# A change to a kernel

A Trainium2 kernel in raw Bass. Each change is traced through the code before it is run; then its result is given, and at the end why.

## The inputs

From the reference program:

~~~python
D_MODEL = 1024
BATCH = 1
SEQ = 256
DEPTH = 2
N_META = 16
N_HEADS = 16
N_KV_HEADS = 4
HEAD_DIM = 64
GROUP = N_HEADS // N_KV_HEADS
WINDOW = 128
BLOCK = 128
ATTN_SCALE = 1.0 / math.sqrt(HEAD_DIM)
Q_DIM = N_HEADS * HEAD_DIM
KV_DIM = N_KV_HEADS * HEAD_DIM
QKV_DIM = Q_DIM + 2 * KV_DIM
NEG_INF = -1e30
NUM_BUCKETS = 32
MAX_EXACT = NUM_BUCKETS // 2
MAX_DISTANCE = 128
RWKV_HEAD = 64
RWKV_HEADS = D_MODEL // RWKV_HEAD
D_DECAY_LORA = 64
D_AAA_LORA = 64
D_GATE_LORA = 160
GN_EPS = 64e-5
D_FF = int(round(8 * D_MODEL / 3 / 256)) * 256
N_EXPERTS = 8
TOP_K = 2
D_FF_EXPERT = 7 * D_MODEL // 2
ALPHA = (2 * DEPTH) ** 0.25
BETA = (8 * DEPTH) ** -0.25
LN_EPS = 1e-5
N_ATTN = (DEPTH + 1) // 2
N_RWKV = DEPTH // 2
kernel_name = "hybrid_swa_sink_rwkv7_moe_deepnorm"
~~~

The reference program's inputs, by name, type and shape:

~~~text
x: float32 [1, 256, 1024]
meta_tokens: float32 [16, 1024]
rel_bias: float32 [32, 16]
ln_mix_g: float32 [2, 1024]
ln_mix_b: float32 [2, 1024]
ln_ffn_g: float32 [2, 1024]
ln_ffn_b: float32 [2, 1024]
attn_w_qkv: float32 [1, 1024, 1536]
attn_b_qkv: float32 [1, 1536]
attn_sinks: float32 [1, 16]
attn_w_o: float32 [1, 1024, 1024]
rwkv_mu: float32 [1, 6, 1024]
rwkv_w0: float32 [1, 1024]
rwkv_w1: float32 [1, 1024, 64]
rwkv_w2: float32 [1, 64, 1024]
rwkv_a0: float32 [1, 1024]
rwkv_a1: float32 [1, 1024, 64]
rwkv_a2: float32 [1, 64, 1024]
rwkv_g1: float32 [1, 1024, 160]
rwkv_g2: float32 [1, 160, 1024]
rwkv_k_k: float32 [1, 1024]
rwkv_k_a: float32 [1, 1024]
rwkv_r_k: float32 [1, 16, 64]
rwkv_w_rkv: float32 [1, 3, 1024, 1024]
rwkv_lnx_g: float32 [1, 1024]
rwkv_lnx_b: float32 [1, 1024]
rwkv_w_o: float32 [1, 1024, 1024]
ffn_w_gu: float32 [1, 1024, 5632]
ffn_w_down: float32 [1, 2816, 1024]
moe_router: float32 [1, 1024, 8]
moe_w_gu: float32 [1, 8, 1024, 7168]
moe_w_down: float32 [1, 8, 3584, 1024]
~~~

## The kernel

This version passes the check below. Parts that the changes do not touch are left out, as marked.

~~~python
from contextlib import ExitStack
import numpy as np
import concourse.bass as bass
from concourse import mybir
from concourse.alu_op_type import AluOpType as ALU
F32, I32 = mybir.dt.float32, mybir.dt.int32
F32R = mybir.dt.float32r
ACT = mybir.ActivationFunctionType
AX = mybir.AxisListType
P = 128
D = 1024
KC = D // P
N_META, SEQ = 16, 256
# ... lines 14 to 16 left out
D_FF, D_FFE, EXPERTS = 2816, 3584, 8
# ... lines 18 to 42 left out
CH = 64
N_CH = 1 + SEQ // CH
START = [0] + [N_META + CH * i for i in range(SEQ // CH)]
# ... lines 46 to 54 left out
def recurrence_order():
# ... lines 56 to 58 left out
    for c in range(N_CH):
        more = ["bk"] if c < N_CH - 1 else []
        parts["first", c] = (halves(["b_ra", "k_ra", "l_v"] + more, c),
# ... lines 62 to 72 left out
    order = [("first", 0)] + [("level", 0, i) for i in range(len(levels_of(0)))]
    for c in range(N_CH):
# ... lines 75 to 78 left out
        if c + 1 < N_CH:
            ahead = [("first", c + 1)] + [("level", c + 1, i) for i in range(len(levels_of(c + 1)))]
# ... lines 81 to 102 left out
QUADS = 4
PIECE = 448
GROUPS = D_FFE // (QUADS * PIECE)
KT = PIECE // 32
OUT_PIECE = D // QUADS
BIG = 2 * QUADS * PIECE
PH = KC // 2
BIG_GU = 2 * GROUPS * PH
BIG_EXPERT = BIG_GU + D_FFE * D // P // BIG
N_BIG = EXPERTS * BIG_EXPERT
BIG_SLOTS = 8
IN_RING = [2, 3, 0, 1]
IN_ARENA, IN_ROWS = 3, 1
CAP = 96
# ... lines 117 to 133 left out
BLK = 32
BLOCKS = CAP // BLK
MASKS = ["low2", "low2T", "upper_eq", "upper"] + [f"off{b}" for b in LEVELS] + ["eye64"]
def build(nc, A, OUT):
    ctx = ExitStack()
    with ctx:
        def sb(name, shape, dtype=F32):
            return ctx.enter_context(nc.sbuf_tensor(name, shape, dtype))
        def sem(name):
            return ctx.enter_context(nc.semaphore(name))
# ... lines 144 to 150 left out
        ones_d = sb("ones_d", [P, P])
        same_head = sb("same_head", [P, P])
# ... lines 153 to 163 left out
        PS = ctx.enter_context(nc.psum_tensor("PS", [P, 8, 512], F32))
# ... lines 165 to 251 left out
        hid_T = sb("hid_T", [P, GROUPS, BLOCKS, PIECE])
        hn_hi = sb("hn_hi", [P, TT, D], F32R)
        hn_lo = sb("hn_lo", [P, TT, D], F32R)
        ROWS_AT = KC * EXPERTS * CAP + GROUPS * BLOCKS * PIECE
# ... lines 256 to 266 left out
        hid = next_of(BLOCKS, PIECE)
# ... lines 268 to 273 left out
        before = next_of(EXPERTS, EXPERTS)
# ... lines 275 to 287 left out
        big = [ring_flat[:, BIG * i:BIG * (i + 1)] for i in IN_RING]
        big += [carve(BIG_AT + BIG * i, BIG) for i in range(IN_ARENA)] + [carve(ROWS_AT + BIG * i, BIG) for i in range(IN_ROWS)]
# ... lines 290 to 308 left out
        big_loaded = [sem(f"expert_slab_loaded{j}") for j in range(BIG_SLOTS)]
        big_used = sem("expert_slab_multiplied")
# ... lines 311 to 321 left out
        s_line_out = sem("bias_line_stored")
        s_bias = [sem(f"bias{t}_loaded") for t in range(len(Q_TILES))]
        s_ones = sem("ones_row_set")
        qkv_kept = sem("qkv_kept")
        sc_ps, sc_dve = sem("scores_in_psum"), sem("scores_dve_steps")
        sc_exp, sc_norm = sem("probs_exponentiated"), sem("probs_normalised")
        nrm = sem("norm_steps")
        pT_ps, pT_kept = sem("probs_T_in_psum"), sem("probs_T_kept")
        o_ps, o_kept, o_split = sem("attn_out_in_psum"), sem("attn_out_rounded"), sem("attn_out_split")
        scattered = sem("expert_out_scattered")
        zsum = [sem(f"residual{i}_added") for i in range(4)]
        z_front = [sem(f"residual{i}_six_tiles_summed") for i in range(3)]
        ln_pe = [sem(f"ln{i}_sums") for i in range(4)]
        ln_dve = [sem(f"ln{i}_vector_steps") for i in range(4)]
        ln_act = [sem(f"ln{i}_scalar_steps") for i in range(4)]
        mixed, xx_steps = sem("mixed"), sem("shift_steps")
        rkv_kept = sem("rkv_kept")
        l1_ps, l1_kept = sem("lora_in_psum"), sem("lora_kept")
        l2_ps, l2_kept, g_kept = sem("lora_out_in_psum"), sem("lora_wa_kept"), sem("lora_g_kept")
        r_kept = sem("r_times_decay_kept")
        rk_steps, rk_set = sem("receptance_times_key"), sem("bonus_terms_set")
        pads = sem("pads_cleared")
        pre_dve, pre_act, pre_pe = sem("prep_vector_steps"), sem("prep_scalar_steps"), sem("prep_sums")
        c_dve, c_pe = sem("chunk_vector_steps"), sem("chunk_products")
        c_act, c_pool = sem("chunk_scalar_steps"), sem("chunk_gpsimd_steps")
        gn_dve, gn_act, gn_pe = sem("gn_vector_steps"), sem("gn_scalar_steps"), sem("gn_sums")
        gn_pool = sem("gn_centered_gated")
# ... lines 349 to 362 stand in the diff
            sp.dma_start(rbias[0:33, :], A["rel_bias"]).then_inc(s_attn, 16)
            sp.dma_start(onehot[0:33, :], A["onehot"]).then_inc(s_attn, 16)
            sp.dma_start(h[:, 0:4, :], A["h0"][:, 0:4, :]).then_inc(s_h0, 16)
            sp.dma_start(h[:, 4:KC, :], A["h0"][:, 4:KC, :]).then_inc(s_h0_rest, 16)
            for i in range(4):
                sp.dma_start(quarter(ring[:, 0, :], i), quarter(A["slabs"][0, :, :], i))\
                  .then_inc(loaded[0] if i == 3 else first_part[i], 16)
            for j in range(1, SLOTS):
                if j == SL_WO:
                    for s in s_bias:
                        sp.wait_ge(s, 32)
                sp.dma_start(ring[:, j, :], A["slabs"][j, :, :]).then_inc(loaded[j], 16)
            def more_slabs(first, last, used):
                whole = -(-first // SLOTS), last // SLOTS
                for n in range(first, SLOTS * whole[0]):
                    sp.wait_ge(used, n - SLOTS + 1)
                    sp.dma_start(ring[:, n % SLOTS, :], A["slabs"][n, :, :]).then_inc(loaded[n % SLOTS], 16)
                with sp.Fori(*whole) as i:
                    for j in range(SLOTS):
                        sp.wait_ge(used, SLOTS * i + (j - SLOTS + 1))
                        sp.dma_start(ring[:, j:j + 1, :],
                                     A["slabs"][bass.ds(SLOTS * i + j, 1), :, :].rearrange("s p c -> p s c"))\
                          .then_inc(loaded[j], 16)
                for n in range(SLOTS * whole[1], last):
                    sp.wait_ge(used, n - SLOTS + 1)
                    sp.dma_start(ring[:, n % SLOTS, :], A["slabs"][n, :, :]).then_inc(loaded[n % SLOTS], 16)
            more_slabs(SLOTS, SL_MOE, slab_taken)
            def load_big(j, n):
                sp.dma_start(big[j].unsqueeze(1), A["moe"][bass.ds(n, 1), :, :].rearrange("s p c -> p s c"))\
                  .then_inc(big_loaded[j], 16)
# ... lines 393 to 396 left out
            for j in range(len(IN_RING), BIG_SLOTS - IN_ROWS):
                load_big(j, j)
            sp.wait_ge(x_ps, JOBS)
            for j in range(BIG_SLOTS - IN_ROWS, BIG_SLOTS):
                load_big(j, j)
            with sp.Fori(1, N_BIG // BIG_SLOTS) as i:
                for j in range(BIG_SLOTS):
                    sp.wait_ge(big_used, BIG_SLOTS * i + (j - BIG_SLOTS + 1))
                    load_big(j, BIG_SLOTS * i + j)
            sp.wait_ge(rt_dve, RT_FLAG)
            with sp.If(sp.value_load(flag[0:1, 0:1]) > 0):
                with sp.Fori(0, PASSES - 1) as i:
                    for j in range(BIG_SLOTS):
                        sp.wait_ge(big_used, N_BIG * i + (N_BIG + j - BIG_SLOTS + 1))
                        if j == BIG_SLOTS - IN_ROWS:
                            sp.wait_ge(x_ps, JOBS * i + 2 * JOBS)
                        load_big(j, j)
                    with sp.Fori(1, N_BIG // BIG_SLOTS) as c:
                        for j in range(BIG_SLOTS):
                            sp.wait_ge(big_used, N_BIG * i + BIG_SLOTS * c + (N_BIG + j - BIG_SLOTS + 1))
                            load_big(j, BIG_SLOTS * c + j)
# ... lines 418 to 422 left out
        def _(pool):
# ... lines 424 to 433 left out
            for t, (q0, qn, kn) in enumerate(Q_TILES):
                at = 1
                for s, k0, k1 in KEYS[t]:
                    src = bass.AP(tensor=scratch.tensor, offset=s * LINE + T - q0 - qn + k0,
                                  ap=[[1, qn], [2 * LINE, HEADS], [1, k1 - k0]])
                    pool.dma_start(bias_of(t)[0:qn, :, at:at + k1 - k0], src).then_inc(s_bias[t], 16)
                    at = at + k1 - k0
            pool.wait_ge(qkv_kept, KEPT_V)
            for tile, row, source, first, n in V_ROWS:
                rows = v_tail if source == 4 else vn[:, source, :]
                pool.dma_start(vn[row:row + n, tile, :], rows[first:first + n, :]).then_inc(s_vrows, 16)
            pool.dma_start(ones_d[:, :], A["squares"][:, P:2 * P]).then_inc(s_const, 16)
            pool.dma_start(same_head[:, :], A["squares"][:, 2 * P:3 * P]).then_inc(s_const, 16)
# ... lines 447 to 484 left out
            for part, c, *level in order:
# ... lines 486 to 489 left out
                if part == "first":
                    for g in range(2):
                        at = (slice(None), slice(4 * g, 4 * g + 4), slice(0, n))
                        pool.wait_ge(c_dve, DV["b_ra", c, 0, g])
                        pool.tensor_tensor(out=ttm[q][at], in0=ltm[q][at], in1=mask("low2T"), op=ALU.mult)\
                            .then_inc(c_pool, 1)
                    for g in range(2):
                        at = (slice(None), slice(4 * g, 4 * g + 4), slice(0, n))
                        pool.wait_ge(c_pool, PV["ttm0", c, 0, g])
                        pool.tensor_tensor(out=ttm[q][at], in0=ttm[q][at], in1=mask("eye64"), op=ALU.add)\
                            .then_inc(c_pool, 1)
                elif part == "level":
                    for g in range(2):
                        at = (slice(None), slice(4 * g, 4 * g + 4), slice(0, n))
                        if len(levels_done) >= 2:
                            pool.wait_ge(c_pe, PT[("u", *levels_done[-2], g)])
                        pool.tensor_tensor(out=otm[len(levels_done) % 2][at], in0=ltm[q][at],
                                           in1=mask(f"off{LEVELS[level[0]]}"), op=ALU.mult).then_inc(c_pool, 1)
                    levels_done.append((c, level[0]))
                elif part == "x" and c:
                    at = (slice(None), slice(None), slice(START[c], START[c] + n))
                    pool.tensor_tensor(out=z[at], in0=r_[at], in1=k_[at], op=ALU.mult).then_inc(rk_steps, 1)
                    pool.wait_ge(rk_steps, c)
                    pool.tensor_tensor(out=z[at], in0=z[at], in1=v_all("r_k", n), op=ALU.mult).then_inc(rk_set, 1)
# ... lines 514 to 524 left out
        def _(pe):
            def products(n, b, width, pieces, tokens_stay=False, before=None, whole=True):
                def mm(out, w, x, start, stop):
                    return pe.matmul(out, x, w, start=start, stop=stop) if tokens_stay else \
                        pe.matmul(out, w, x, start=start, stop=stop)
                if whole:
                    pe.wait_ge(hi_set, n + 1)
                for i, (c, hi, lo, out, start, stop) in enumerate(pieces):
                    if before is not None:
                        before(i)
                    w = w_hi[:, b, width * c:width * (c + 1)]
                    mm(out, w, hi, start, False)
                    last = mm(out, w, lo, False, False)
                last.then_inc(hi_free, 1)
                pe.wait_ge(slab_taken, n + 1)
                for c, hi, lo, out, start, stop in pieces:
                    last = mm(out, w_lo[:, b, width * c:width * (c + 1)], hi, False, stop)
                last.then_inc(slab_used, 1)
            def linear(base, outs, chunks, x_hi, x_lo, ready, kept=None, before_out=0, cols=slice(0, T)):
                for n in range(base, base + outs * chunks // TILES):
                    tiles = [(t, *divmod((n - base) * TILES + t, chunks)) for t in range(TILES)]
                    if n == base and chunks < TILES:
                        tiles.sort(key=lambda x: (x[2], x[1]))
                    def before(i):
                        _, m, k = tiles[i]
                        if k == 0 and m == 2 and base == SL_DN:
                            pe.wait_ge(gu_free, FT + 2)
                        if k == 0 and kept is not None and m + before_out >= 8:
                            pe.wait_ge(kept, m + before_out - 7)
                        if m == 0:
# ... lines 555 to 563 stand in the diff
                    pe.wait_ge(z_front[l], FRONT - 1)
                    mm = pe.matmul(PS[:, 0, cols], ones_d[:, :], sq[:, KC - 1, cols], start=True, stop=False)
                    if l == 0:
                        mm.then_inc(gu_free, 2)
                    for k in range(FRONT, KC):
                        pe.wait_ge(zsum[l], k + 1)
                        mm = pe.matmul(PS[:, 0, cols], ones_d[:, :], z[:, k, cols], start=False, stop=k == KC - 1)
                    mm.then_inc(ln_pe[l], 1)
                for k in range(KC):
                    pe.wait_ge(ln_act[l], k + 1)
                    mm = pe.matmul(PS[:, 1, cols], ones_d[:, :], sq[:, k, cols], start=k == 0, stop=k == KC - 1)
                mm.then_inc(ln_pe[l], 1)
                if l < 3:
                    keep_clock((16, 28, 13)[l])
            pe.wait_ge(s_attn, 32)
            for i in range(3):
                n = min(512, 2 * LINE - 512 * i)
                pe.matmul(PS[0:HEADS, i, 0:n], rbias[0:33, :], onehot[0:33, 512 * i:512 * i + n],
                          start=True, stop=True).then_inc(s_line_ps, 1)
            for i in range(3):
                pe.matmul(PS[:, 7, 0:256], onehot[0:33, 0:P], onehot[0:33, 0:256], start=True, stop=True)
            pe.wait_ge(s_line, 3)
            def before(t):
                if t < KC:
                    pe.wait_ge(h_split, t + 1)
                if t % 4 == 0:
                    pe.wait_ge(hi_set if t == 12 else first_hi, SL_K + 1 if t == 12 else t // 4 + 1)
# ... lines 591 to 629 left out
            def transposes(u):
# ... lines 631 to 635 left out
                for p in range(2):
                    for i, (_, n) in enumerate(parts):
                        at = qn * (len(parts) * p + i)
                        mm = pe.transpose(PS[0:n, 2 + u % 2, at:at + qn], pr[0:qn, u % 4, p, 1 + P * i:1 + P * i + n],
# ... lines 640 to 674 left out
            for u in range(len(UNITS)):
# ... lines 676 to 684 left out
                if s == 3:
# ... lines 686 to 690 left out
                    elif r == 4:
# ... lines 692 to 739 left out
            for i, (name, m) in enumerate(ITEMS):
                at = slice(P * m, P * (m + 1))
# ... lines 742 to 749 left out
                elif name == "w":
                    bank_free(i)
                    bank_free(i + 1)
                    for p in range(2):
                        pe.matmul(PS[:, (i + p) % 8, 0:T], w2a2[64 * p:64 * p + 64, at],
# ... lines 755 to 771 left out
            for i in range(3):
                for n in range(SL_RKV + 4 * i, SL_RKV + 4 * (i + 1)):
                    base = SL_RKV + 4 * i
                    def before(t):
                        m, k = divmod((n - base) * TILES + t, KC)
                        if k == 0:
                            if i == 0:
                                bank_free(len(ITEMS) + m)
                            elif i == 1:
                                pe.wait_ge(rkv_kept, m + 1)
                            elif m < 4:
                                pe.wait_ge(rkv_kept, 8 + m + 1)
                            elif m < 6:
# ... lines 785 to 811 left out
            def per_head(g, b, n_out, width, *pairs, col=0):
                for m in range(4 * g, 4 * g + 4):
                    at = col + CH * (m - 4 * g)
                    for i, (lhsT, rhs) in enumerate(pairs):
                        for p in range(2):
                            mm = pe.matmul(PS[64 * p:64 * p + n_out, b + g, at:at + width],
# ... lines 818 to 850 left out
            for part, c, *level in order:
                n, q = tokens_of(c), c % 2
                last = len(levels_of(c)) - 1
                if part == "first":
# ... lines 855 to 870 left out
                elif part == "level":
# ... lines 872 to 880 left out
                    for g in range(2):
# ... lines 882 to 884 left out
                        if i < last:
# ... lines 886 to 888 left out
                elif part == "x":
# ... lines 890 to 898 left out
                elif part == "sa":
                    for g in range(2):
                        dv(g, "xm", c)
                        dv(g, "t+", c, last)
                        per_head(g, 6, n, CH, (by_token(ttm[q], c, n), by_token(xm, c, CH)))
                elif part == "y":
# ... lines 905 to 913 left out
                elif part[:-1] == "bonus":
                    i = int(part[-1])
                    pe.wait_ge(rk_set, N_CH - 1)
                    for g in range(2):
                        if i:
                            dv(0, "bonus", c, 0)
                        else:
                            dv(g, "t+", c, last)
                    for m in range(4):
                        mm = pe.matmul(PS[:, m, TEXT], same_head[:, :], z[:, 4 * i + m, TEXT], start=True, stop=True)
# ... lines 924 to 963 left out
            def gather(o):
                def rows_of(j, rows, first):
                    half, k = divmod(j, KC)
                    for t in range(TT):
                        mm = pe.matmul(PS[:, X_BANK[j % 8], 0:HALF], rows[:, t, P * k:P * k + P],
                                       pick[:, t, 4 * half:4 * half + 4, :].rearrange("p e c -> p (e c)"),
                                       start=first and t == 0, stop=not first and t == TT - 1)
# ... lines 971 to 985 left out
                    rows_of(j, hn_hi, True)
                    rows_of(j, hn_lo, False).then_inc(x_ps, 1)
            def gates_of_slots(o):
                pe.wait_ge(rt_dve, RT_GATES)
                for e in range(EXPERTS):
                    for t in range(TT):
                        mm = pe.matmul(PS[0:CAP, 4, 2 * EXPERTS * e:2 * EXPERTS * (e + 1)], pick[:, t, e, :],
                                       gates_hl[:, t, :, :].rearrange("p i e -> p (i e)"), start=t == 0, stop=t == TT - 1)
                mm.then_inc(slots_ps, 1)
            def slots_to_tokens(o):
                pe.wait_ge(slots_kept, o + 1)
                for e in range(EXPERTS):
                    for t in range(TT):
                        mm = pe.transpose(PS[0:CAP, 4 + e // 2, TOKENS * (e % 2) + P * t:TOKENS * (e % 2) + P * (t + 1)],
                                          pick[:, t, e, :].bitcast(F32), eye[:, :])
                mm.then_inc(put_ps, 1)
            def scatter(q, e, part):
                pe.wait_ge(yn_split, 2 * q + (part + 1))
                bank = 4 + 2 * part
                for m in range(4 * part, 4 * part + 4):
                    out = PS[:, bank + m % 4 // 2, TOKENS * (m % 2):TOKENS * (m % 2 + 1)]
                    pe.matmul(out, yn_hi[0:CAP, P * m:P * m + P], put[0:CAP, e, :], start=True, stop=False)
                    mm = pe.matmul(out, yn_lo[0:CAP, P * m:P * m + P], put[0:CAP, e, :], start=False, stop=True)
                mm.then_inc(scattered, 1)
            def sums_of_last_norm(added):
                for k in range(KC):
                    pe.wait_ge(zsum[3], added + k // 2 + 1)
# ... lines 1013 to 1020 stand in the diff
                def quad(j):
                    return slice(BLK * j, BLK * (j + 1))
                def gate_or_up(i, w):
                    phase, bank = i // PH, 3 * (i // PH % 2)
                    if i == PH:
                        if e:
                            pe.wait_ge(zsum[3], 4 * q - 1)
                        else:
                            pe.wait_ge(put_kept, 2 * o + 2)
                    if i % PH == 0 and phase == 2:
                        pe.wait_ge(gate_used, GROUPS * q + 1)
                    if i % PH == 0 and phase == 3:
                        pe.wait_ge(rows_set, GROUPS * q + 1)
                    for c in range(2):
                        k = 2 * (i % PH) + c
                        mm = pieces(lambda j, b: PS[quad(j), bank + b, 0:PIECE],
                                    lambda b: x_all[:, k, CAP * e + BLK * b:CAP * e + BLK * (b + 1)],
# ... lines 1038 to 1045 stand in the diff
                        t, j = divmod(first + x, QUADS)
                        tiles.setdefault(t, []).append((j, w[:, OUT_PIECE * x:OUT_PIECE * (x + 1)]))
                    for t, parts in tiles.items():
# ... lines 1049 to 1062 stand in the diff
                    if e == 0:
                        if i == BIG_SLOTS_AT:
                            gates_of_slots(o)
                        if i == BIG_PUT:
                            slots_to_tokens(o)
# ... lines 1068 to 1073 stand in the diff
            scatter(EXPERTS - 1, EXPERTS - 1, 0)
            scatter(EXPERTS - 1, EXPERTS - 1, 1)
            sums_of_last_norm(4 * EXPERTS - 3).then_inc(ln_pe[3], 1)
            with pe.If(pe.value_load(flag[0:1, 0:1]) > 0):
                with pe.Fori(1, PASSES) as i:
                    tokens_to_rows(0)
                    tokens_to_rows(1)
                    pe.wait_ge(zsum[3], 4 * EXPERTS * i + 1)
                    gather(i)
                    for e in range(EXPERTS):
                        expert(i, EXPERTS * i + e, e)
                    scatter(EXPERTS * i + (EXPERTS - 1), EXPERTS - 1, 0)
                    scatter(EXPERTS * i + (EXPERTS - 1), EXPERTS - 1, 1)
                sums_of_last_norm(4 * EXPERTS * PASSES - 3).then_inc(summed_again, 1)
            layer_norm(3)
        @block.scalar
        def _(act):
            def round_slab(n):
                act.wait_ge(loaded[n % SLOTS], 16 * (n // SLOTS + 1))
                if n >= 2:
                    act.wait_ge(hi_free, n - 1)
                    act.wait_ge(slab_taken, n - 1)
                act.activation(w_hi[:, n % 2, :], ring[:, n % SLOTS, :], ACT.Copy).then_inc(hi_set, 1)
            def round_quarter(n, i):
                if i == 0:
                    act.wait_ge(loaded[n % SLOTS], 16 * (n // SLOTS + 1))
                    act.wait_ge(hi_free, n - 1)
                    act.wait_ge(slab_taken, n - 1)
                act.activation(quarter(w_hi[:, n % 2, :], i), quarter(ring[:, n % SLOTS, :], i), ACT.Copy)\
# ... lines 1103 to 1120 left out
            for k in range(KC):
                if k == 4:
                    act.wait_ge(s_h0_rest, 16)
                act.activation(sq_r[:, k, :], h[:, k, :], ACT.Copy).then_inc(h_hi_set, 1)
            for i in range(4):
                act.wait_ge(loaded[0] if i == 3 else first_part[i], 16)
                act.activation(quarter(w_hi[:, 0, :], i), quarter(ring[:, 0, :], i), ACT.Copy)\
# ... lines 1128 to 1136 left out
            act.activation(kx_last[:, :, 0:17], kx[:, :, 0:17], ACT.Copy).then_inc(qkv_kept, 1)
            act.activation(kx_last[:, :, 17:KN_MAX], kx[:, :, 65:T + 1], ACT.Copy).then_inc(qkv_kept, 1)
            round_slab(SL_Q + 1)
            act.wait_ge(slab_used, SL_V + 1)
            for t in range(3):
                n = min(P, T - P * t)
                act.activation(vn[0:n, t, :] if t < 2 else v_tail[0:n, :], PS[0:n, 2 + t, 0:256], ACT.Copy)\
# ... lines 1144 to 1156 left out
            def keep_out(w):
# ... lines 1158 to 1160 left out
                act.activation(o_hi[:, m:m + 2, q0:q0 + qn],
                               PS[:, 4 + w % 2, 0:2 * qn].rearrange("p (m q) -> p m q", m=2), ACT.Copy).then_inc(o_kept, 1)
            def keep_transposed(u):
# ... lines 1164 to 1167 left out
                for i, (_, n) in enumerate(parts):
                    a = act.activation(prT[0:n, u // 2 % 2, :, i, m % 2, 0:qn], src[0:n, :, i, ::-1], ACT.Copy)
# ... lines 1170 to 1191 left out
            def round_hidden(f):
                act.wait_ge(gu_free, f + 3)
                act.activation(dh_hi[:, f, :], dh[:, f % 2, :], ACT.Copy).then_inc(dense_hi, 1)
# ... lines 1195 to 1206 left out
            def round_mix(i, ks):
                for k in ks:
                    act.wait_ge(mixed, 24 + 8 * i + k + 1)
                    act.activation(mix_hi[i][:, k, :], mix[i][:, k, :], ACT.Copy).then_inc(mix_hi_set, 1)
# ... lines 1211 to 1215 left out
            act.activation(hidden[64:128, 0, :], PS[64:128, 4, 0:T], ACT.Copy).then_inc(l1_kept, 1)
# ... lines 1217 to 1224 left out
            for j in range(12):
# ... lines 1226 to 1228 left out
                if j < 8:
                    act.wait_ge(slab_used, n + 1)
                    for m in (2 * j % 8, 2 * j % 8 + 1):
                        act.activation((v_, k_)[j // 4][:, m, :], PS[:, m, 0:T], ACT.Copy).then_inc(rkv_kept, 1)
# ... lines 1233 to 1248 left out
                if j == 7:
                    for k in range(KC):
                        a = act.activation(kk[:, k, :], k_[:, k, :], ACT.Copy, scale=v_of("k_k", k))
# ... lines 1252 to 1257 left out
            for part, c, *level in order:
                n, q = tokens_of(c), c % 2
                i = level[0] if level else 0
                at = {"x": 4, "sa": 6, "y": 4, "level": 0, "first": 2}.get(part)
                name = {"x": "x", "sa": "sa", "y": "y", "level": "u", "first": "bk"}.get(part)
                if at is None or part == "first" and c == N_CH - 1:
# ... lines 1264 to 1267 left out
                for g in range(2):
                    heads = slice(4 * g, 4 * g + 4)
                    act.wait_ge(c_pe, PT[name, c, i, g])
                    rows = PS[:, at + g, 0:256].rearrange("p (m t) -> p m t", m=4)
                    if part == "first":
                        out, rows = bk_nat[q][:, :, heads, :], PS[:, 2 + g, :].rearrange("p (k m t) -> p k m t", k=2, m=4)
                    elif part == "level":
                        out, rows = um[:, heads, 0:n], rows[:, :, 0:n]
                    elif part == "y":
# ... lines 1277 to 1279 left out
                    act.activation(out, rows, ACT.Copy).then_inc(c_act, 1)
# ... lines 1281 to 1292 left out
            for k in range(KC):
                act.wait_ge(gn_dve, gn_out(k))
                act.activation(out_hi[:, k, TEXT], r_[:, k, TEXT], ACT.Copy).then_inc(out_hi_set, 1)
# ... lines 1296 to 1298 left out
            def round_rows(o):
                for t in range(TT):
                    act.wait_ge(hn_ps, TT * o + (t + 1))
                    act.activation(hn_hi[:, t, :].rearrange("p (b c) -> p b c", b=2), PS[:, 2 * t:2 * t + 2, :],
                                   ACT.Copy).then_inc(hn_hi_set, 1)
            def keep_gathered(o):
                for j in range(0, JOBS, 2):
                    half, k = divmod(j, KC)
                    act.wait_ge(x_ps, JOBS * o + (j + 1))
                    act.activation(x_all[:, k, HALF * half:HALF * (half + 1)], PS[:, X_BANK[j % 8], 0:HALF],
                                   ACT.Copy).then_inc(x_kept_a, 1)
            def expert(o, q, e):
                if e:
                    round_out(q - 1, e - 1)
                else:
                    act.wait_ge(put_ps, o + 1)
                    for c in range(2):
                        act.activation(put[0:CAP, 4 * c:4 * c + 4, :].rearrange("p (b e) t -> p b (e t)", b=2),
                                       PS[0:CAP, 4 + 2 * c:6 + 2 * c, :], ACT.Copy).then_inc(put_kept, 1)
                for g in range(GROUPS):
                    act.wait_ge(big_used, BIG_EXPERT * q + 2 * PH * g + PH)
                    if e or g:
                        act.wait_ge(hidT_set, GROUPS * q + g)
                    act.activation(hid, PS[:, 0:BLOCKS, 0:PIECE], ACT.Sigmoid).then_inc(gated, 1)
            def round_out(q, e):
                act.wait_ge(big_used, BIG_EXPERT * q + BIG_EXPERT)
                for j in (0, 2):
# ... lines 1326 to 1331 stand in the diff
                    act.wait_ge(y_moved_a, 2 * q + (i + 1))
                    act.wait_ge(y_moved_v, 2 * q + (i + 1))
                    act.activation(yn_hi[0:CAP, at], y_rows[0:CAP, at], ACT.Copy, scale=gate).then_inc(yn_rounded, 1)
            round_rows(0)
            act.activation(z[:, :, TEXT], h[:, :, TEXT], ACT.Copy, scale=ALPHA).then_inc(zsum[3], 1)
            act.wait_ge(rt_dve, RT_EXP)
            act.activation(ex[:, :, :], ex[:, :, :], ACT.Exp).then_inc(rt_act, 1)
            act.wait_ge(rt_act, 1)
            act.activation(hid[:, 0, 0:1], ex[:, 0, 0:1], ACT.Sigmoid)
# ... lines 1341 to 1347 stand in the diff
                    round_rows(i)
# ... lines 1349 to 1355 stand in the diff
            class Steps:
                def __init__(self, s, n=0):
                    self.s, self.n = s, n
                def step(self, ins):
                    self.n = self.n + 1
                    ins.then_inc(self.s, 1)
                    dve.wait_ge(self.s, self.n)
                def mark(self, ins):
                    self.n = self.n + 1
                    ins.then_inc(self.s, 1)
            tt = lambda o, a, b, op=ALU.mult: dve.tensor_tensor(out=o, in0=a, in1=b, op=op)
            def split_slab(n):
                dve.wait_ge(hi_set, n + 1)
                if n >= 2:
                    dve.wait_ge(slab_used, n - 1)
                tt(w_lo[:, n % 2, :], ring[:, n % SLOTS, :], w_hi[:, n % 2, :].bitcast(F32), ALU.subtract)\
                    .then_inc(slab_taken, 1)
            def left(lo, x, hi, wait, value, done):
                dve.wait_ge(wait, value)
                tt(lo, x, hi.bitcast(F32), ALU.subtract).then_inc(done, 1)
            def residual(l, base, chunks, cols=slice(0, T), first_bank=0):
                slabs = KC * chunks // TILES
                for n in range(slabs):
                    dve.wait_ge(slab_used, base + n + 1)
                    for m in range(KC):
                        if (chunks * (m + 1) - 1) // TILES == n:
                            dve.scalar_tensor_tensor(out=z[:, m, cols], in0=h[:, m, cols], scalar=ALPHA,
# ... lines 1383 to 1431 left out
            def split_out(w):
                t, m = UNITS[2 * w]
                q0, qn, kn = Q_TILES[t]
                left(o_lo[:, m:m + 2, q0:q0 + qn], PS[:, 4 + w % 2, 0:2 * qn].rearrange("p (m q) -> p m q", m=2),
                     o_hi[:, m:m + 2, q0:q0 + qn], o_kept, w + 1, o_split)
# ... lines 1437 to 1442 left out
            for u, (t, m) in enumerate(UNITS):
# ... lines 1444 to 1455 left out
                if u >= 6 and u % 2 == 0:
                    split_out(u // 2 - 3)
            split_out(len(UNITS) // 2 - 3)
            split_out(len(UNITS) // 2 - 2)
            split_out(len(UNITS) // 2 - 1)
# ... lines 1461 to 1611 left out
            for part, c, *level in order:
# ... lines 1613 to 1626 left out
                if part == "first":
                    at = MASKS.index("upper_eq")
                    wide = [P, 2, KC // 2, n]
                    for x, out, b in (("b_ra", b_ra[q], 0), ("k_ra", k_ra[q], 2)):
                        for g in range(2):
                            dve.wait_ge(c_pe, PT[x, c, 0, g])
                            begin()
                            step(tt(out[:, :, 4 * g:4 * g + 4, 0:n],
                                    PS[:, b + g, :].rearrange("p (m k t) -> p k m t", k=2, m=4)[:, :, :, 0:n],
                                    masks[:, at:at + 2, 0:n].unsqueeze(2).broadcast_to(wide)))
# ... lines 1637 to 1642 left out
                elif part == "level":
# ... lines 1644 to 1653 left out
                elif part[:-1] == "bonus":
# ... lines 1655 to 1659 left out
                elif part == "s":
# ... lines 1661 to 1718 left out
            def build_picks(first, half):
                four = [P, TT, EXPERTS // 2, CAP]
                at = slice(4 * half, 4 * half + 4)
                tt(pick[:, :, at, :], first.unsqueeze(1).unsqueeze(1).broadcast_to(four),
                   place[:, :, at].unsqueeze(3).broadcast_to(four), ALU.is_equal).then_inc(picked, 1)
# ... lines 1724 to 1732 left out
                                            scalar=1.0, in1=sel[:, :, :], op0=ALU.add, op1=ALU.mult))
            assert s.n == RT_POS
            build_picks(numbers[:, 0:CAP], 0)
            split_rows(0, 1)
            dve.wait_ge(rt_pe, 4)
            s.step(dve.tensor_reduce(out=most[0:1, :], in_=PS[0:1, 6, 32:32 + EXPERTS], axis=AX.X, op=ALU.max))
            s.step(dve.tensor_scalar(flag[0:1, :], most[0:1, :], CAP + 1.0, None, ALU.is_ge))
            assert s.n == RT_FLAG
            build_picks(numbers[:, 0:CAP], 1)
            dve.wait_ge(rt_act, 1)
            s.step(tt(gates[:, :, :], ex[:, :, :], sel[:, :, :]))
            s.step(dve.tensor_reduce(out=top[:, :], in_=gates[:, :, :], axis=AX.X, op=ALU.add))
            s.step(dve.reciprocal(top[:, :], top[:, :]))
            s.step(tt(gates[:, :, :], gates[:, :, :], top[:, :].unsqueeze(2).broadcast_to(two)))
            s.step(dve.tensor_copy(gates_hl[:, :, 0, :], gates[:, :, :]))
            s.step(tt(gates_hl[:, :, 1, :], gates[:, :, :], gates_hl[:, :, 0, :].bitcast(F32), ALU.subtract))
            assert s.n == RT_GATES
            def keep_slot_gates(o):
                dve.wait_ge(slots_ps, o + 1)
                at = 2 * EXPERTS + 1
                dve.tensor_copy(slot_gate[0:CAP, :], PS[0:CAP, 4, 0:at * EXPERTS - EXPERTS:at]).then_inc(pads, 1)
                dve.wait_ge(pads, o + 1)
                tt(slot_gate[0:CAP, :], slot_gate[0:CAP, :], PS[0:CAP, 4, EXPERTS:at * EXPERTS:at], ALU.add)\
                    .then_inc(slots_kept, 1)
            def split_out(q, e):
                dve.wait_ge(big_used, BIG_EXPERT * q + BIG_EXPERT)
                for j in (1, 3):
# ... lines 1760 to 1765 stand in the diff
                    dve.scalar_tensor_tensor(out=yn_lo[0:CAP, at], in0=y_rows[0:CAP, at], scalar=slot_gate[0:CAP, e:e + 1],
                                             in1=yn_hi[0:CAP, at].bitcast(F32), op0=ALU.mult, op1=ALU.subtract)\
                       .then_inc(yn_split, 1)
            def add_out(q, part):
                dve.wait_ge(scattered, 2 * q + (part + 1))
                for i in range(2):
                    m = 4 * part + 2 * i
                    at = z[:, m:m + 2, N_META:T]
                    tt(at, at, PS[:, 4 + 2 * part + i, :].rearrange("p (m t) -> p m t", m=2), ALU.add).then_inc(zsum[3], 1)
            def expert(o, q, e):
                if e:
                    split_out(q - 1, e - 1)
                    add_out(q - 1, 0)
                    add_out(q - 1, 1)
                else:
                    keep_slot_gates(o)
                for g in range(GROUPS):
                    dve.wait_ge(gated, GROUPS * q + (g + 1))
                    tt(hid, hid, PS[:, 0:BLOCKS, 0:PIECE]).then_inc(gate_used, 1)
                    dve.wait_ge(gate_used, GROUPS * q + (g + 1))
                    dve.wait_ge(big_used, BIG_EXPERT * q + 2 * PH * (g + 1))
                    tt(hid, hid, PS[:, 3:3 + BLOCKS, 0:PIECE]).then_inc(rows_set, 1)
                    dve.wait_ge(rows_set, GROUPS * q + (g + 1))
                    dve.transpose(hid_T[:, g, :, :].rearrange("p b c -> p (b c)"), hid.rearrange("p b c -> p (b c)"))\
                       .then_inc(hidT_set, 1)
            keep_gathered(0)
# ... lines 1792 to 1798 stand in the diff
                with dve.Fori(1, PASSES) as i:
                    split_rows(i, 0)
                    split_rows(i, 1)
                    build_picks(numbers[:, bass.ds(CAP * i, CAP)], 0)
                    build_picks(numbers[:, bass.ds(CAP * i, CAP)], 1)
# ... lines 1804 to 1810 stand in the diff
                dve.wait_ge(zsum[3], 4 * EXPERTS * PASSES + 1)
            layer_norm(3)
def slabs_of(tiles):
    n = tiles.shape[0] // TILES
    return tiles.reshape(n, TILES, P, P).transpose(0, 2, 1, 3).reshape(n, P, TILES * P)
def tiles_of(w):
    k, m = w.shape
    return w.reshape(k // P, P, m // P, P).transpose(2, 0, 1, 3).reshape(-1, P, P)
def gate_up_tiles(w):
    k, f = w.shape
    t = w.reshape(k // P, P, 2, f // 2 // P, P).transpose(3, 2, 0, 1, 4)
    return t.reshape(-1, P, P)
def chunked(v):
    return v.reshape(-1, P).T
def t5_buckets():
    n = np.arange(T)
    f = np.maximum(n, 1).astype(np.float32)
    large = 16 + (np.log(f / np.float32(16)) / np.float32(np.log(8.0)) * np.float32(16)).astype(np.int32)
    return np.where(n < 16, n, np.minimum(large, 31))
def constants():
    onehot = np.zeros((33, 2, LINE), np.float32)
    buckets = t5_buckets()
    for x in range(LINE):
        d = T - 1 - x
        for s in range(2):
            ok = d >= 0 and (s == 0 or d < WINDOW)
            onehot[buckets[d] if ok else 32, s, x] = 1.0
# ... lines 1838 to 1847 left out
    before = np.broadcast_to((np.arange(8)[None, :] < np.arange(8)[:, None]).astype(np.float32), (P, 8, 8))
# ... lines 1849 to 1861 left out
def layout(x, meta_tokens, rel_bias, ln_mix_g, ln_mix_b, ln_ffn_g, ln_ffn_b, attn_w_qkv, attn_b_qkv, attn_sinks,
# ... lines 1863 to 1874 left out
    for e in range(EXPERTS):
        gate_up = moe_w_gu[0, e].reshape(KC, P, 2, GROUPS, QUADS * PIECE).transpose(3, 2, 0, 1, 4)
        gate_up = gate_up.reshape(BIG_GU, 2, P, QUADS * PIECE).transpose(0, 2, 1, 3).reshape(BIG_GU, P, BIG)
        down = moe_w_down[0, e].reshape(GROUPS, QUADS, KT, 32, D).transpose(1, 3, 0, 2, 4).reshape(P, -1, BIG)
        moe += [gate_up, down.transpose(1, 0, 2)]
# ... lines 1880 to 1910 left out
~~~

## The check

Each version is built for the chip and then run in the instruction-level simulator with its race detector on. The run must end, and the outputs must be finite and agree with the reference within bounds. A version can fail by a data race, a semaphore race, a deadlock, NaN or inf, wrong values, a read of memory that it has not written, or a refusal by the build. The simulator fills memory that was never written with NaN and refuses most reads of bytes that still belong to an earlier tile.

## Change 1, to the kernel above

~~~diff
--- before.py
+++ after.py
@@ -349,14 +349,18 @@
         rt_pe, rt_dve, rt_act = sem("router_products"), sem("router_vector_steps"), sem("router_scalar_steps")
         picked = sem("picks_built")
         yn_rounded, yn_split = sem("expert_out_rounded"), sem("expert_out_split")
+        last_out = sem("blocks_of_last_expert_out_in_psum")
         y_moved_a, y_moved_v = sem("out_rows_moved_by_scalar"), sem("out_rows_moved_by_vector")
         slots_ps, slots_kept = sem("slot_gates_in_psum"), sem("slot_gates_kept")
         put_ps, put_kept = sem("puts_in_psum"), sem("puts_kept")
         summed_again = sem("last_norm_summed_again")
         s_out = sem("out_stored")
-        def moved(j, b):
+        def out_at(b, last):
+            return ((6, 7, 5)[b], 0) if last else (6 + b // 2, OUT_PIECE * (b % 2))
+        def moved(j, b, last=False):
+            bank, at = out_at(b, last)
             return (y_rows[BLK * b:BLK * (b + 1), OUT_PIECE * j:OUT_PIECE * (j + 1)],
-                    PS[BLK * j:BLK * (j + 1), 6 + b // 2, OUT_PIECE * (b % 2):OUT_PIECE * (b % 2 + 1)])
+                    PS[BLK * j:BLK * (j + 1), bank, at:at + OUT_PIECE])
         block = ctx.enter_context(nc.Block())
         @block.sync
         def _(sp):
@@ -555,9 +559,10 @@
                             pe.wait_ge(ready[0], ready[1](k))
                     products(n, n % 2, P, [(t, x_hi(k), x_lo(k), PS[:, m, cols], k == 0, k == chunks - 1)
                                            for t, m, k in tiles], before=before)
-            def keep_clock(n):
+            def keep_clock(n, bank=7):
                 for _ in range(n):
-                    pe.matmul(PS[:, 7, 0:P], same_head[:, :], ones_d[:, :], start=True, stop=True)
+                    mm = pe.matmul(PS[:, bank, 0:P], same_head[:, :], ones_d[:, :], start=True, stop=True)
+                return mm
             def layer_norm(l):
                 cols = columns_of(l)
                 if l < 3:
@@ -1013,8 +1018,9 @@
                     mm = pe.matmul(PS[:, 0, TEXT], ones_d[:, :], z[:, k, TEXT], start=k == 0, stop=k == KC - 1)
                 return mm
             def expert(o, q, e):
-                def pieces(out, x, w, first, last):
-                    for b in range(BLOCKS):
+                by_block = e == EXPERTS - 1
+                def pieces(out, x, w, first, last, blocks=range(BLOCKS)):
+                    for b in blocks:
                         for j, piece in w:
                             mm = pe.matmul(out(j, b), x(b), piece, start=first(b), stop=last, skip_group_check=True)
                     return mm
@@ -1038,8 +1044,8 @@
                                     [(j, w[:, PIECE * (QUADS * c + j):PIECE * (QUADS * c + j + 1)]) for j in range(QUADS)],
                                     lambda b: k == 0, k == KC - 1)
                     return mm
-                def down(i, w):
-                    if i == 0 and e:
+                def down(i, w, blocks=range(BLOCKS)):
+                    if i == 0 and e and 0 in blocks:
                         pe.wait_ge(zsum[3], 4 * q + 1)
                     first, tiles = BIG // OUT_PIECE * i, {}
                     for x in range(BIG // OUT_PIECE):
@@ -1049,14 +1055,15 @@
                         g, c = divmod(t, KT)
                         if c == 0 and parts[0][0] == 0:
                             pe.wait_ge(hidT_set, GROUPS * q + (g + 1))
-                        mm = pieces(lambda j, b: PS[quad(j), 6 + b // 2, OUT_PIECE * (b % 2):OUT_PIECE * (b % 2 + 1)],
+                        mm = pieces(lambda j, b: PS[quad(j), out_at(b, by_block)[0],
+                                                    out_at(b, by_block)[1]:out_at(b, by_block)[1] + OUT_PIECE],
                                     lambda b: hid_T[:, g, b, BLK * c:BLK * (c + 1)], parts,
-                                    lambda b: t == 0 and b % 2 == 0, t == GROUPS * KT - 1)
+                                    lambda b: t == 0 and out_at(b, by_block)[1] == 0, t == GROUPS * KT - 1, blocks)
                     return mm
                 if e == 0:
                     pe.wait_ge(x_kept_a, KC * o + KC)
                     pe.wait_ge(x_kept_v, KC * o + KC)
-                for i in range(BIG_EXPERT):
+                for i in range(BIG_GU if by_block else BIG_EXPERT):
                     pe.wait_ge(big_loaded[i % BIG_SLOTS], 16 * BIG_EXPERT // BIG_SLOTS * q + 16 * (i // BIG_SLOTS + 1))
                     w = big[i % BIG_SLOTS]
                     (gate_or_up(i, w) if i < BIG_GU else down(i - BIG_GU, w)).then_inc(big_used, 1)
@@ -1068,6 +1075,18 @@
                     elif i == BIG_SCATTER:
                         scatter(q - 1, e - 1, 0)
                         scatter(q - 1, e - 1, 1)
+                if by_block:
+                    for b in range(BLOCKS):
+                        for i in range(BIG_GU, BIG_EXPERT):
+                            if b == 0:
+                                pe.wait_ge(big_loaded[i % BIG_SLOTS],
+                                           16 * BIG_EXPERT // BIG_SLOTS * q + 16 * (i // BIG_SLOTS + 1))
+                            mm = down(i - BIG_GU, big[i % BIG_SLOTS], [b])
+                            if i == BIG_EXPERT - 1:
+                                mm.then_inc(last_out, 1)
+                            elif b == BLOCKS - 1:
+                                mm.then_inc(big_used, 1)
+                    keep_clock(14, 0).then_inc(big_used, 1)
             gather(0)
             for e in range(EXPERTS):
                 expert(0, e, e)
@@ -1326,6 +1345,18 @@
                     for b in range(BLOCKS):
                         a = act.activation(*moved(j, b), ACT.Copy)
                     a.then_inc(y_moved_a, 1)
+                round_rows_out(q, e)
+            def round_last_out(o, q):
+                for b in range(BLOCKS):
+                    act.wait_ge(last_out, BLOCKS * o + (b + 1))
+                    a = act.activation(*moved(0, b, True), ACT.Copy)
+                    if b < BLOCKS - 1:
+                        a = act.activation(*moved(2, b, True), ACT.Copy)
+                    if b:
+                        a.then_inc(y_moved_a, 1)
+                act.wait_ge(y_moved_a, 2 * q + 2)
+                round_rows_out(q, EXPERTS - 1)
+            def round_rows_out(q, e):
                 gate = slot_gate[0:CAP, e:e + 1]
                 for i in range(2):
                     at = slice(GROUP * i, GROUP * (i + 1))
@@ -1341,7 +1372,7 @@
             keep_gathered(0)
             for e in range(EXPERTS):
                 expert(0, e, e)
-            round_out(EXPERTS - 1, EXPERTS - 1)
+            round_last_out(0, EXPERTS - 1)
             act.wait_ge(rt_dve, RT_FLAG)
             with act.If(act.value_load(flag[0:1, 0:1]) > 0):
                 with act.Fori(1, PASSES) as i:
@@ -1349,7 +1380,7 @@
                     keep_gathered(i)
                     for e in range(EXPERTS):
                         expert(i, EXPERTS * i + e, e)
-                    round_out(EXPERTS * i + (EXPERTS - 1), EXPERTS - 1)
+                    round_last_out(i, EXPERTS * i + (EXPERTS - 1))
             layer_norm(3)
         @block.vector
         def _(dve):
@@ -1760,6 +1791,17 @@
                     for b in range(BLOCKS):
                         y = dve.tensor_copy(*moved(j, b))
                     y.then_inc(y_moved_v, 1)
+                split_rows_out(q, e)
+            def split_last_out(o, q):
+                for b in range(BLOCKS):
+                    dve.wait_ge(last_out, BLOCKS * o + (b + 1))
+                    y = dve.tensor_copy(*moved(1, b, True))
+                    if b == BLOCKS - 1:
+                        y.then_inc(y_moved_v, 1)
+                    y = dve.tensor_copy(*moved(3, b, True))
+                dve.tensor_copy(*moved(2, BLOCKS - 1, True)).then_inc(y_moved_v, 1)
+                split_rows_out(q, EXPERTS - 1)
+            def split_rows_out(q, e):
                 for i in range(2):
                     at = slice(GROUP * i, GROUP * (i + 1))
                     dve.wait_ge(yn_rounded, 2 * q + (i + 1))
@@ -1792,7 +1834,7 @@
             dve.wait_ge(zsum[3], 1)
             for e in range(EXPERTS):
                 expert(0, e, e)
-            split_out(EXPERTS - 1, EXPERTS - 1)
+            split_last_out(0, EXPERTS - 1)
             add_out(EXPERTS - 1, 0)
             add_out(EXPERTS - 1, 1)
             with dve.If(dve.value_load(flag[0:1, 0:1]) > 0):
@@ -1804,7 +1846,7 @@
                     keep_gathered(i)
                     for e in range(EXPERTS):
                         expert(i, EXPERTS * i + e, e)
-                    split_out(EXPERTS * i + (EXPERTS - 1), EXPERTS - 1)
+                    split_last_out(i, EXPERTS * i + (EXPERTS - 1))
                     add_out(EXPERTS * i + (EXPERTS - 1), 0)
                     add_out(EXPERTS * i + (EXPERTS - 1), 1)
                 dve.wait_ge(summed_again, 1)
~~~

### Trace

1. Inventory, in diff order.
 - Setup: new semaphore `last_out`; `out_at` sends the last expert's blocks 0, 1, 2 to banks 6, 7, 5 at column 0; `moved` gains `last`.
 - `keep_clock`: takes a bank, returns its last matmul.
 - PE `expert`: `by_block` for e = 7; `pieces` and `down` take a block list; the slab loop stops at `BIG_GU` when `by_block`.
 - PE, new loop: block outermost, slabs inside; `last_out` per block, `big_used` in block 2, then `keep_clock(14, 0)` on bank 0.
 - Scalar: `round_last_out`, with the tail split off as `round_rows_out`.
 - Vector: `split_last_out`, `split_rows_out`.
 - Call sites in the first pass and in the `Fori` are switched.

2. Constants. QUADS·PIECE = 1792, so GROUPS = 2 and KT = 14. BIG = 3584, PH = 4, BIG_GU = 16, and the down part is 3584·1024/128/3584 = 8 slabs, so BIG_EXPERT = 24. BLOCKS = 3, OUT_PIECE = 256.

3. Does `big_used` still rise by 24 per expert? For e = 7 the gate loop gives 16. In block 2, slabs 16 to 22 give 7, since i = 23 takes the `last_out` branch. `keep_clock(14, 0).then_inc(big_used, 1)` gives the last one, so the total is 24. In the first pass expert 7 starts at 168: 184 after gate/up, 185 when block 2 has finished slab 16, 191 after slab 22, 192 after the clock matmuls.

4. Can the loader overwrite a slab that a later block still needs? All eight down slabs sit in slots 0 to 7 through three passes. In the repeat path the loader waits `N_BIG * i + (N_BIG + j - BIG_SLOTS + 1)`: 185 for j = 0 and 192 for j = 7. Those values appear only in block 2, after that slab's last use; the Trainium skill's TensorE page says matmuls start and end in program order. Slot 7's clock matmul follows its last reader.

5. Can PE hang waiting for eight resident slabs? Slab 16 goes into slot 0 once slab 8 is used, and slab 23 once slab 15 is used. Both are gate/up slabs counted before the down loop. The wait is 48q + 16·(16//8 + 1) = 48q + 48, three loads per slot per expert. Only b = 0 waits, and nothing replaces the slabs before b = 2.

6. Other waits on middle values: Vector's `2 * PH * (g + 1)` needs 24q + 16 for g = 1, and Scalar needs 24q + 12. Gate/up alone reaches both, so `hidT_set` can reach 2q + 2 without any down work.

7. Bank 5 for block 2: it held the third block of the up product. Could Vector still be reading it? The reader is `tt(hid, hid, PS[:, 3:3 + BLOCKS, 0:PIECE])` for g = 1, followed by the transpose that increments `hidT_set`. In block 0, slab 20 starts tile 14 with c = 0 and j = 0, and waits for `hidT_set` at 2q + 2. Block 2 comes later on the same queue, so the read is done.

8. Banks 6 and 7 at the start: `if i == 0 and e and 0 in blocks` waits for `zsum[3]` at 4q + 1, meaning that all four additions of expert q-1 are made. Was `scatter(q - 1, ...)` issued by then? `BIG_SCATTER` is left out, but gate/up at i == PH waits for 4q - 1, which needs part 0 of that scatter, so in the working loop it must precede i = 4. The shortened loop to 16 still contains it.

9. Accumulation flags. For ordinary experts `out_at(b, False)[1] == 0` is true for b = 0 and 2, the old `b % 2 == 0`. For the last expert all three start at column 0 in their own banks, so each starts its own group at t = 0. Slab 0 covers t = 0 with j = 0 to 3, so every quadrant of a bank gets its start. The PSUM page makes the clear cover bank × quadrants written; no open group shares them. Tile 3, split between slabs 0 and 1, merely accumulates. Stop is at t = 27.

10. Are PE writes and reads in one bank at once? After `last_out` = 1 readers take bank 6 while PE writes 7; after 2 they take bank 7 while PE writes 5; after 3 they take bank 5 while PE writes 0. A slow reader only lags further behind, on banks not yet rewritten. Bank 0 was last read by the gate steps before `hidT_set` 2q + 2.

11. Scalar against Vector in one bank: Scalar reads quadrants 0 and 2 of banks 6 and 7, and quadrant 0 of bank 5. Vector reads 1 and 3 everywhere, and quadrant 2 of bank 5 only. No bank × quadrant is shared. The 15 uncovered-or-doubled candidates: 4 quads × 3 blocks = 12 moves, Scalar 5 and Vector 7, each exactly once. The figure 15 is corrected to 12.

12. `y_moved_a`: b = 0 gives none, b = 1 increments on `moved(2, 1)`, b = 2 on `moved(0, 2)`, so 2 per expert. `y_moved_v`: `moved(1, 2)` then `moved(2, 2)`, also 2. Cumulative 2q thresholds stay valid.
 - Half 0 needs quads 0 and 1: Scalar waits for `y_moved_a` at 2q + 2, then `y_moved_v` at 2q + 1.
 - Half 1 needs quads 2 and 3: `y_moved_v` at 2q + 2 follows `moved(3, 2)` and comes with `moved(2, 2)`.
 - Vector's `yn_lo` waits for `yn_rounded`, so it inherits these, its own writes included.

13. Could `y_rows`, `yn_hi` or `yn_lo` be overwritten while expert q-1 still uses them, now that the full `big_used` wait is gone? `last_out` comes from PE after `scatter(q - 1, ...)`, which waited for `yn_split` of both halves; those Vector steps follow Scalar's rounding. The `last_out` wait carries the same order.

14. Riskiest spot: `scatter(..., 0)` after the last expert writes banks 4 and 5, and bank 5 now holds block 2. It waits for `yn_split` at 2q + 1. Is `moved(2, 2)` surely done, since `yn_rounded` 2q + 1 needs only `moved(1, 2)`? Vector issues `moved(3, 2)` and `moved(2, 2)` ahead of the `yn_lo` step that raises `yn_split`. The PSUM page calls VectorE's queue strict FIFO, and the VectorE page says an unheld next op may start early, yet the increment comes at completion of a later op that itself waited. The same one-signal-for-earlier-copies form covers blocks 0 and 1. Scalar's `moved(0, 2)` is covered by `y_moved_a` 2q + 2. Part 1 on banks 6 and 7 waits for 2q + 2.

15. `last_out` in the repeat path: PE adds 3 per pass, the readers wait for 3·o + b + 1, and o is 0 first, then i from 1. PE alone increments it.

16. Clock matmuls: `same_head` and `ones_d` are the operands that existing calls use; output 128 columns in one bank. `sums_of_last_norm` restarts bank 0 later with `start=k == 0`, on PE. `keep_clock` always has n > 0, so `mm` is bound.

17. Names: `round_rows_out` and `split_rows_out` are defined before their first call, though after the text that names them. The moved copies are fp32 PSUM reads into SBUF, with the earlier shapes.

18. Weighing: no fault found. The riskiest new access is the scatter into bank 5, closed by `yn_split` coming from a Vector step behind all bank-5 copies. A pass is the forecast.

Verdict before the run: it passes the check (chance of passing: 88 in 100).

### Result

The version passed the check. It also gave the right result on a Trainium2 chip.

## Why change 1 passed

A near version failed with a data race:

~~~text
PsumBankConflict: PSUM bank conflict (core 0): DVE READ(PS) and the earlier PE WRITE(PS) both use PSUM bank 6, partitions 32-63, and nothing orders them: the earlier instruction is PE instruction #11062 and engine DVE is only synchronized with PE instructions through #11052.
Prior Instruction I-11721 :  PE Matmult out=[dt.float32@PS_set+134400:[[4096, 32], [1, 256]]] in=[dt.float32@ring_set+9472:[[14336, 128], [1, 256]], dt.float32@hid_T_set+512:[[2688, 128], [1, 32]]] start_tensor_calc=False stop_tensor_calc=False tile_size=(128, 32) tile_position=(0, 32) 
[cut]
~~~

From that version to this one:

~~~diff
--- before.py
+++ after.py
@@ -356,7 +356,10 @@
         summed_again = sem("last_norm_summed_again")
         s_out = sem("out_stored")
-        def moved(j, b):
+        def out_at(b, last):
+            return ((6, 7, 5)[b], 0) if last else (6 + b // 2, OUT_PIECE * (b % 2))
+        def moved(j, b, last=False):
+            bank, at = out_at(b, last)
             return (y_rows[BLK * b:BLK * (b + 1), OUT_PIECE * j:OUT_PIECE * (j + 1)],
-                    PS[BLK * j:BLK * (j + 1), 6 + b // 2, OUT_PIECE * (b % 2):OUT_PIECE * (b % 2 + 1)])
+                    PS[BLK * j:BLK * (j + 1), bank, at:at + OUT_PIECE])
         block = ctx.enter_context(nc.Block())
         @block.sync
@@ -1016,4 +1019,5 @@
                 return mm
             def expert(o, q, e):
+                by_block = e == EXPERTS - 1
                 def pieces(out, x, w, first, last, blocks=range(BLOCKS)):
                     for b in blocks:
@@ -1052,12 +1056,12 @@
                         if c == 0 and parts[0][0] == 0:
                             pe.wait_ge(hidT_set, GROUPS * q + (g + 1))
-                        mm = pieces(lambda j, b: PS[quad(j), 6 + b // 2, OUT_PIECE * (b % 2):OUT_PIECE * (b % 2 + 1)],
+                        mm = pieces(lambda j, b: PS[quad(j), out_at(b, by_block)[0],
+                                                    out_at(b, by_block)[1]:out_at(b, by_block)[1] + OUT_PIECE],
                                     lambda b: hid_T[:, g, b, BLK * c:BLK * (c + 1)], parts,
-                                    lambda b: t == 0 and b % 2 == 0, t == GROUPS * KT - 1, blocks)
+                                    lambda b: t == 0 and out_at(b, by_block)[1] == 0, t == GROUPS * KT - 1, blocks)
                     return mm
                 if e == 0:
                     pe.wait_ge(x_kept_a, KC * o + KC)
                     pe.wait_ge(x_kept_v, KC * o + KC)
-                by_block = e == EXPERTS - 1
                 for i in range(BIG_GU if by_block else BIG_EXPERT):
                     pe.wait_ge(big_loaded[i % BIG_SLOTS], 16 * BIG_EXPERT // BIG_SLOTS * q + 16 * (i // BIG_SLOTS + 1))
@@ -1346,7 +1350,7 @@
                 for b in range(BLOCKS):
                     act.wait_ge(last_out, BLOCKS * o + (b + 1))
-                    a = act.activation(*moved(0, b), ACT.Copy)
+                    a = act.activation(*moved(0, b, True), ACT.Copy)
                     if b < BLOCKS - 1:
-                        a = act.activation(*moved(2, b), ACT.Copy)
+                        a = act.activation(*moved(2, b, True), ACT.Copy)
                     if b:
                         a.then_inc(y_moved_a, 1)
@@ -1792,9 +1796,9 @@
                 for b in range(BLOCKS):
                     dve.wait_ge(last_out, BLOCKS * o + (b + 1))
-                    y = dve.tensor_copy(*moved(1, b))
+                    y = dve.tensor_copy(*moved(1, b, True))
                     if b == BLOCKS - 1:
                         y.then_inc(y_moved_v, 1)
-                    y = dve.tensor_copy(*moved(3, b))
-                dve.tensor_copy(*moved(2, BLOCKS - 1)).then_inc(y_moved_v, 1)
+                    y = dve.tensor_copy(*moved(3, b, True))
+                dve.tensor_copy(*moved(2, BLOCKS - 1, True)).then_inc(y_moved_v, 1)
                 split_rows_out(q, EXPERTS - 1)
             def split_rows_out(q, e):
~~~

The easiest place to break is the overlap created by `last_out`: Scalar and Vector copy block b while PE writes block b + 1. The PSUM page of the Trainium skill gives the deciding rule: two engines may not use one bank × quadrant at once, even at different columns.

The line that keeps it is `return ((6, 7, 5)[b], 0) if last else (6 + b // 2, OUT_PIECE * (b % 2))`, used by `down` and by every `moved(..., True)`. A new block therefore never goes into the bank still being copied, and `out_at(b, by_block)[1] == 0` starts each bank's group.

The near version kept `6 + b // 2`, so blocks 0 and 1 shared bank 6. Its message fits. PS offset 134400 is 32 · 4096 + 6 · 512 + 256: partition 32, bank 6, column 256. `hid_T_set+512` is 448 + 64: block 1, c = 2. So PE #11062 writes block 1 in quadrant 1. Vector, ordered only through #11052, reads there; the read is not named, but is likely `moved(1, 0)`, whose `last_out` wait covers block 0 alone.

Bank 5 is free for block 2 after the `hidT_set` wait, and the later `scatter` into it waits on `yn_split`, raised behind the copies.

The trace in hindsight. The forecast was right. Step 10 decided it: with banks 6, 7, 5 and then 0, PE always writes a bank other than the one being copied. Steps 7 and 14 close bank 5 before and after. One figure is false: step 11's "The 15 uncovered-or-doubled candidates" should be 4 · 3 = 12 moves, as that step itself then says. Step 8 leans on the left-out value of `BIG_SCATTER`, inferred from the printed wait for `4 * q - 1`. The simulator's pass leaves no bank conflict in the orders it checked, and the correct chip result agrees for the runs made; whether the repeat pass under `flag` was taken is not shown.

To carry over. When a change lets PE start one output block while other engines copy the previous one, check that consecutive blocks lie in different PSUM banks (or quadrants), since disjoint columns of one bank × quadrant still conflict.
